# A change to a kernel

A Trainium2 kernel in raw Bass for eight cores. Each change is traced through the code before it is run; then its result is given, and at the end why.

## The inputs

From the reference program:

~~~python
D_MODEL = 1024
BATCH = 1
SEQ = 512
DEPTH = 1
CHUNK = 64
EPS = 1e-6
NEG_INF = -1e30
SSD_EXPAND = 2
D_SSD = SSD_EXPAND * D_MODEL
SSD_HEAD_DIM = 64
SSD_HEADS = D_SSD // SSD_HEAD_DIM
SSD_GROUPS = 4
SSD_STATE = 128
CONV_K = 4
CONV_DIM = D_SSD + 2 * SSD_GROUPS * SSD_STATE
ATTN_HEAD_DIM = 64
ATTN_HEADS = D_MODEL // ATTN_HEAD_DIM
ATTN_KV_HEADS = 4
ROPE_DIM = ATTN_HEAD_DIM // 4
ROPE_THETA = 500000.0
IDX_HEADS = 8
IDX_DIM = 64
DSA_MAX_TOPK = 256
QBLOCK = 128
IN_SIZES = (D_SSD, CONV_DIM, SSD_HEADS,
            ATTN_HEADS * ATTN_HEAD_DIM, ATTN_KV_HEADS * ATTN_HEAD_DIM, ATTN_KV_HEADS * ATTN_HEAD_DIM,
            IDX_HEADS * IDX_DIM, IDX_DIM, IDX_HEADS,
            D_MODEL, D_MODEL)
IN_DIM = sum(IN_SIZES)
PEER_HEADS = 8
PEER_TOPK = 16
N_KEYS = 128
N_EXPERTS = N_KEYS * N_KEYS
PEER_DKEY = 128
PEER_BLOCK = 128
kernel_name = "hybrid_ssd_dsa_peer_adaln_block"
~~~

The reference program's inputs, by name, type and shape, before any split over the cores:

~~~text
x: float32 [1, 512, 1024]
c: float32 [1, 1024]
positions: int32 [1, 512]
w_ada: float32 [1, 1024, 6144]
b_ada: float32 [1, 6144]
g_norm1: float32 [1, 1024]
g_norm2: float32 [1, 1024]
w_in: float32 [1, 1024, 9320]
conv_w: float32 [1, 4, 3072]
conv_b: float32 [1, 3072]
dt_bias: float32 [1, 32]
a_log: float32 [1, 32]
d_skip: float32 [1, 32]
g_ssd: float32 [1, 2048]
q_norm_g: float32 [1, 64]
k_norm_g: float32 [1, 64]
w_ssd_br: float32 [1, 2048, 1024]
w_attn_br: float32 [1, 1024, 1024]
w_out: float32 [1, 1024, 1024]
w_peer_q: float32 [1, 1024, 1024]
peer_subkeys: float32 [1, 8, 2, 128, 64]
peer_u: float32 [1, 16384, 1024]
peer_v: float32 [1, 16384, 1024]
~~~

## The kernel

This version passes the check below. Parts that the changes do not touch are left out, as marked.

~~~python
from contextlib import ExitStack
from itertools import islice
import numpy as np
import concourse.bass as bass
from concourse import mybir
P = 128
CORES = 8
T, D = 512, 1024
OWN = T // CORES
OWN0 = T - OWN
NT, NK = T // P, D // P
EPS = 1e-6
BIG = 1e30
SSD_H, SSD_P, SSD_G, SSD_N = 32, 64, 4, 128
D_SSD = SSD_H * SSD_P
NY = D_SSD // P
GH = SSD_H // SSD_G
NX = (D_SSD + 2 * SSD_G * SSD_N) // P
CONV_K = 4
AH, KVH, DH = 16, 4, 64
HH = AH // 2
IH = 8
TOPK = 128
ROT = 8
ROPE_THETA = 500000.0
PH, PK, NKEYS = 8, 16, 128
QH = PH // 2
C_Z, C_XS, C_B, C_C, C_DT = 0, 2048, 4096, 4608, 5120
C_Q, C_K, C_QI, C_KI, C_WI, C_G = 5152, 6176, 6688, 7200, 7264, 7272
NSMALL = SSD_H + DH + IH
CW = 512
UW = 1024
RING = 8
AC = 512
THIRD = 2 * D
SLOTS = QH * PK
TWO_PI = 2 * np.pi
C1 = 6.28125
C2 = float(np.float32(int((TWO_PI - C1) * 2 ** 21) / 2 ** 21))
C3 = float(np.float32(TWO_PI - C1 - C2))
MAGIC = 12582912.0
PI_F = 3.1415925
OWN_PRODUCTS = ("z0", "z1", "gs", "ga")
ROW_TILES = (3, 8, 12)
ROW_BLOCKS = (("U", 0), ("U", 1), ("V", 0), ("U", 2), ("V", 1), ("U", 3), ("V", 2), ("V", 3))
GATHERS = [(n, PK * j + i) for n, j in ROW_BLOCKS for i in range(PK)]
GATHER_AT = {g: i for i, g in enumerate(GATHERS)}
FIRST_ROUNDS = 6
ATTN0 = 6
TP_BANK = (2, 3, 4, 5, 6, 4, 5, 6, 7)
OUT_UNITS = [(n, j) for n in range(2) for j in (0, 2, 1, 3)]
def unit_names():
    u = []
    for k in range(NK // 2):
        u += [("ada0", 4 * k + i) for i in range(4)] + [("kv", k)]
    rows = iter([("row", j) for j in range(4 * NK)])
    tiles = iter([("b", j) for j in range(4)] + [(f"xs{b}", j) for b in range(SSD_G) for j in range(4)])
    u += [("qi", j) for j in range(4)] + [next(tiles)] + [("q", j) for j in range(4)] + [next(tiles)] + [("q", j) for j in range(4, 8)]
    u += [("c", 0), ("c", 1), next(tiles), ("c", 2), ("c", 3), next(tiles), next(tiles), next(rows), next(tiles), next(rows)]
    for t in range(NY):
        own = OWN_PRODUCTS[t // 4]
        u += list(islice(tiles, 1)) + [(own, 2 * (t % 4)), (own, 2 * (t % 4) + 1)] + list(islice(rows, 2))
    u += [("br_a", j) for j in range(8)] + [("br_s", j) for j in range(16)]
    u += [("out", 4 * n + j) for n, j in OUT_UNITS] + [("pq", j) for j in range(8)]
    return u
SIDE = [("br_a", 7), ("out", OUT_UNITS[0][1]), ("out", OUT_UNITS[1][1])]
ALL_UNITS = unit_names()
KV_UNITS = [u for u in ALL_UNITS if u[0] == "kv"]
UNITS = [u for u in ALL_UNITS if u not in SIDE and u not in KV_UNITS]
UNIT_AT = {n: i for i, n in enumerate(UNITS)}
VEC_ORDER = {u: i for i, u in enumerate(u for u in UNITS if u[0] == "ada0")}
ROW_ORDER = {u: i for i, u in enumerate(u for u in UNITS if u[0] == "row")}
SPLIT = {u: i for i, u in enumerate(u for u in UNITS if u[0] == "b" or u[0].startswith("xs"))}
PE_UNITS = [u for u in ALL_UNITS if u not in SPLIT and u not in VEC_ORDER and u not in ROW_ORDER and u not in KV_UNITS]
LAST = {u[0]: u for u in PE_UNITS}
PE_ORDER = {u: i for i, u in enumerate(u for u in PE_UNITS if LAST[u[0]] != u)}
PACK = (("b_ada", 2 * NK), ("g1", NK), ("conv_w", NX * CONV_K), ("conv_b", NX), ("dt_bias", SSD_H), ("a_log", SSD_H),
        ("d_skip", SSD_H), ("q_g", DH), ("k_g", DH), ("mask_t", NT), ("pos", NT + 1), ("mask", T))
PACK_AT = [(n, sum(w for _, w in PACK[:i]), w) for i, (n, w) in enumerate(PACK)]
PACK_W = sum(w for _, w in PACK)
class Steps:
    def __init__(self, eng, sem):
        self.eng, self.sem, self.n = eng, sem, 0
    def __call__(self, ins):
        ins.then_inc(self.sem, 1)
        self.n += 1
        return ins
    def wait(self, behind=0):
        if self.n > behind:
            self.eng.wait_ge(self.sem, self.n - behind)
def build(nc, A):
    F, R, U32, I32 = mybir.dt.float32, mybir.dt.float32r, mybir.dt.uint32, mybir.dt.int32
    ALU, ACT, AX = mybir.AluOpType, mybir.ActivationFunctionType, mybir.AxisListType
    BASE = 16512
    KB = 1024
    def at(name, shape, kb, dt=F):
        return nc.alloc_sbuf_tensor_at(name, shape, dt, offset=BASE + int(kb * KB))
    cpos = [64 * KB]
    def const(name, shape, dt=F):
        n = 4 * int(np.prod(shape[1:]))
        t = nc.alloc_sbuf_tensor_at(name, shape, dt, offset=BASE + cpos[0])
        cpos[0] += (n + 31) // 32 * 32
        assert cpos[0] <= 85 * KB, name
        return t
    hTh, hTl = at("hTh", [P, NK, T], 0, R), at("hTl", [P, NK, T], 16, R)
    ring = at("ring", [P, RING, UW], 32)
    ident, ones, tri, after = const("ident", [P, P]), const("ones", [P, P]), const("tri", [P, P]), const("after", [P, P])
# ... lines 108 to 110 left out
    mod, cT = const("mod", [P, NK, 2]), const("cT", [P, NK])
# ... lines 112 to 123 left out
    wi = const("wi", [P, IH // 2])
    side0 = nc.alloc_sbuf_tensor_at("side0", [P, UW], F, offset=BASE + cpos[0])
    dt, ad, w_small = const("dt", [P, NT, SSD_H]), const("ad", [P, NT, SSD_H]), const("w_small", [P, NK, NSMALL])
    sm = const("sm", [P, 96])
    xT = at("xT", [P, NK, T], 85)
    kvw = at("kvw", [P, len(KV_UNITS), UW], 182)
    acc = at("acc", [P, 2, AC // 2], 133)
    cTz = at("cTz", [P, NK, 32], 143)
    xsq = at("xsq", [P, NK, T], 101)
    rms = at("rms", [P, 2, T], 149)
    xdec = at("xdec", [P, NT, CW], 85)
    btok = at("btok", [P, NT, SSD_G, SSD_N], 101)
    bT = at("bT", [P, SSD_G, T], 109)
    cacc, xsl = at("cacc", [P, 2, T], 93), at("xsl", [P, 2, T], 97)
    yT = at("yT", [P, NY, OWN], 125)
    rows1 = at("rows1", [P, 2, CW], 129)
    gt1, sh2 = rows1[:, 0], rows1[:, 1]
    whi = at("whi", [P, 2, UW], 117, R)
    wlo = [at("wlo0", [P, UW], 137, R), at("wlo1", [P, UW], 145, R)]
    ada = at("ada", [P, UW], 133)
    st = at("st", [P, CW], 141)
    mT = at("mT", [P, SSD_H, OWN], 149)
    kk = at("kk", [P, NT, KVH + 1, DH], 157)
    qq = at("qq", [P, HH + IH // 2, DH], 162)
    vt = at("vt", [P, NT, KVH * DH], 165)
    kT = at("kT", [P, 2, T], 169)
    kiT = at("kiT", [P, T], 175)
    qT = at("qT", [P, HH // 2, P], 173)
    qiT = at("qiT", [P, 2, P], 177)
    mb = at("mb", [P, T], 180)
    y = at("y", [P, D_SSD // 2], 182)
    z = at("z", [P, D_SSD // 2], 186)
    rr = at("rr", [P, SSD_H, OWN], 182)
    gs, ga = at("gs", [P, CW], 190), at("ga", [P, CW], 192)
    attn = at("attn", [P, HH * DH], 194)
    ctok = at("ctok", [P, CW], 192)
    cacC = at("cacC", [P, SSD_G, OWN], 190)
    adz = at("adz", [P, 2 * NT - 1, SSD_H], 143)
    cC = at("cC", [P, SSD_G, OWN], 206)
    cbm = at("cbm", [P, SSD_G, OWN], 192)
    hsq = at("hsq", [P, NT * KVH + HH, DH], 196)
    rot = at("rot", [P, 4, 32, ROT], 202)
    spl = at("spl", [P, 4, P], 141)
    rl = at("rl", [P, 4, T], 149)
    sco, work = at("sco", [P, T], 196), at("work", [P, T], 198)
    selm, eqm, cum = at("selm", [P, T], 200), at("eqm", [P, T], 202), at("cum", [P, T], 204)
    pm, pexp, pts = at("pm", [P, 2, T], 196), at("pexp", [P, 2, T], 200), at("pts", [P, 2, NT, P], 109)
    ytmp, ysq = at("ytmp", [P, CW], 204), at("ysq", [P, CW], 204)
    rows2 = at("rows2", [P, 4, CW], 157)
    sc2, gt2, g2, xh = (rows2[:, i] for i in range(4))
    attnT = at("attnT", [P, 4, P], 194)
    side = [at("side1", [P, UW], 175), side0, at("side2", [P, UW], 113)]
    mg, mgt, mgT = at("mg", [P, CW], 173), at("mgt", [P, CW], 175), at("mgT", [P, 4, P], 178)
    x1, h2h, h2T = at("x1", [P, CW], 165), at("h2h", [P, CW], 167), at("h2T", [P, 4, P], 169)
    x1sq = at("x1sq", [P, CW], 171)
    subk = at("subk", [P, PH, NKEYS], 149)
    pq, pqT = at("pq", [P, CW], 171), at("pqT", [P, QH, P], 173)
    sc = at("sc", [P, QH, 2, NKEYS], 182)
    h2 = at("h2", [P, D], 186)
    cand, eqa = at("cand", [P, PK, PK], 190), at("eqa", [P, PK, PK], 191)
    v8, i8 = at("v8", [P, QH, 2, PK], 193), at("i8", [P, QH, 2, PK], 193.5, U32)
    if8 = at("if8", [P, QH, 2, PK], 197.5)
    sv, ci = at("sv", [P, QH, PK], 194.25), at("ci", [P, QH, PK], 194.5, U32)
    cab, cabf = at("cab", [P, 2, 8], 194.75, U32), at("cabf", [P, 2, 8], 195)
    sel, idxf = at("sel", [P, 2, 8], 195.25), at("idxf", [P, SLOTS], 195.5)
    idx = at("idx", [P, SLOTS], 196, U32)
    gsm = at("gsm", [P, QH, 4], 196.25)
    gex, dots, gel, coef = (at(n, [P, SLOTS], 196.5 + 0.25 * i) for i, n in enumerate(("gex", "dots", "gel", "coef")))
    place = at("place", [P, 8, OWN], 198)
    outh = at("outh", [P, CW], 200)
    row_kb = [4 * i for i in range(8)] + [85 + 4 * i for i in range(11)] + [32 + 4 * i for i in range(RING)]
    rows = [at(f"row{i}", [P, D], kb) for i, kb in enumerate(row_kb)]
    NB, OVER_RING = len(row_kb), len(row_kb) - RING
    ctx = ExitStack()
    with ctx:
        bank = [ctx.enter_context(nc.psum_tensor(f"bank{i}", [P, 512], F)) for i in range(8)]
        def sem(name):
            return ctx.enter_context(nc.semaphore(name))
# ... lines 202 to 210 left out
        late_in, row_mm, row_out, row_added = sem("late_in"), sem("row_mm"), sem("row_out"), sem("row_added")
# ... lines 212 to 222 left out
        cb_done, m_done, w_done = sem("cb_done"), sem("m_done"), sem("w_done")
        tp_done, tp_out = sem("tp_done"), sem("tp_out")
# ... lines 225 to 228 left out
        pt_out, pv_done, attn_done = sem("pt_out"), sem("pv_done"), sem("attn_done")
# ... lines 230 to 237 left out
        idx_ready, side_in, gexp_done, dot_done = sem("idx_ready"), sem("side_in"), sem("gexp_done"), sem("dot_done")
# ... lines 239 to 241 left out
        N_LATE = 3
        product_done = {"qi": (qi_done, 1), "q": (q_done, 1), "c": (c_done, 1),
                        "br_s": (brs_done, 2), "br_a": (bra_done, 1), "out": (o_done, 1)}
        for b, name in enumerate(OWN_PRODUCTS):
            product_done[name] = (own_done, b + 1)
        def unit(u):
            if u in KV_UNITS:
                return kvw[:, u[1]]
            return side[SIDE.index(u)][:] if u in SIDE else ring[:, UNIT_AT[u] % RING]
        def wait_unit(eng, u):
            if u in SIDE:
                eng.wait_ge(side_in, 16 * len(SIDE))
                return
            if u in KV_UNITS:
                eng.wait_ge(x_in[u[1]], 32)
                return
            i = UNIT_AT[u]
            eng.wait_ge(unit_in[i % RING], 16 * (i // RING + 1))
        def lo_hi(t, h):
            return t[64 * h:64 * h + 64]
        @block.sync
        def _(sp):
            sp.dma_start(cT[:], A["cT"]).then_inc(c_in, 16)
            def load(i):
                if i >= RING:
                    old = UNITS[i - RING]
                    if old in VEC_ORDER:
                        sp.wait_ge(ada_used, VEC_ORDER[old] + 1)
                    elif old in ROW_ORDER:
                        sp.wait_ge(row_added, ROW_ORDER[old] + 1)
                    elif old in SPLIT:
                        sp.wait_ge(w_lo, SPLIT[old] + 1)
                    elif old in PE_ORDER:
                        sp.wait_ge(unit_used, PE_ORDER[old] + 1)
                    else:
                        sp.wait_ge(*product_done[old[0]])
                sp.dma_start(ring[:, i % RING], A["units"][i]).then_inc(unit_in[i % RING], 16)
            x3 = A["xT"].rearrange("p (k t) -> p k t", k=NK)
            for k in range(0, NK, 2):
                sp.dma_start(xT[:, k:k + 2], x3[:, k:k + 2]).then_inc(x_in[k // 2], 16)
            for i in range(4):
                load(i)
            sp.dma_start(pack[:], A["pack"]).then_inc(first_in, 16)
            def load_kv(j):
                sp.wait_ge(x_in[j], 16)
                sp.dma_start(kvw[:, j], A["kv"][j]).then_inc(x_in[j], 16)
            load_kv(0)
            early = UNIT_AT["ada0", 2 * NK - 1] + 1
            for i in range(4, early):
                load(i)
                if i % 4 == 3:
                    load_kv(i // 4)
            sp.dma_start(w_small[:], A["w_small"].rearrange("p (k c) -> p k c", k=NK)).then_inc(small_in, 16)
            for i in range(early, len(UNITS)):
                if UNITS[i] == ("z0", 0):
                    sp.wait_ge(tp_out, 5)
                    sp.dma_start(gssd[:], A["g_ssd"]).then_inc(late_in, 16)
                    sp.dma_start(rows1[:], A["rows1"].rearrange("p (r c) -> p r c", r=2)).then_inc(late_in, 16)
                    sp.dma_start(rows2[:], A["rows2"].rearrange("p (r c) -> p r c", r=4)).then_inc(late_in, 16)
                if UNITS[i] == ("xs2", 0):
                    sp.wait_ge(tp_out, 9)
                    sp.wait_ge(ix_done, 4)
                    sp.wait_ge(cb_done, 1)
                    sp.wait_ge(w_done, 1)
                    for n, u in enumerate(SIDE):
                        sp.dma_start(side[n][:], A["side"][n]).then_inc(side_in, 16)
                if UNITS[i] == ("pq", 0):
                    sp.wait_ge(y_out, SSD_G)
                    sp.dma_start(subk[:], A["subkeys"].rearrange("p (h n) -> p h n", n=NKEYS)).then_inc(subk_in, 16)
                load(i)
            sp.wait_ge(out_made, 1)
            sp.dma_start(A["out"], outh[:]).then_inc(out_done, 16)
            sp.wait_ge(out_done, 16)
        @block.gpsimd
        def _(pool):
            step = Steps(pool, pool_step)
            for t, v in ((eps, EPS), (ident, 0.0), (ones, 1.0), (tri, 1.0), (after, 1.0), (fold, 0.0)):
                step(pool.memset(t[:], v))
            step(pool.iota(iota16[:], [[1, PK]], base=0, channel_multiplier=0, allow_small_or_imprecise_dtypes=True))
            step.wait()
            step(pool.affine_select(out=ident[:], in_=ident[:], compare_op=ALU.not_equal, fill=1.0, base=0,
                                    pattern=[[-1, P]], channel_multiplier=1))
            step(pool.affine_select(out=tri[:], in_=tri[:], compare_op=ALU.is_ge, fill=0.0, base=0,
# ... lines 325 to 327 left out
            for off in (0, 64, -64):
                step.wait()
                step(pool.affine_select(out=fold[:], in_=fold[:], compare_op=ALU.not_equal, fill=1.0, base=off,
                                        pattern=[[-1, P]], channel_multiplier=1))
            step.wait()
            pool.sem_inc(consts_made, 1)
            def low_part(u):
                m = SPLIT[u]
                pool.wait_ge(w_hi, m + 1)
                pool.tensor_tensor(wlo[m % 2][:], unit(u), whi[:, m % 2].bitcast(F), ALU.subtract).then_inc(w_lo, 1)
            for u in UNITS:
                if u in SPLIT:
                    low_part(u)
                elif u in ROW_ORDER:
                    row, k = u[1] // NK, u[1] % NK
                    if k == 0:
                        wait_unit(pool, u)
                        if row:
                            pool.wait_ge(row_mm, row)
                        else:
                            pool.wait_ge(mod_mm, NK // 2)
                        pool.tensor_scalar(ada[:], unit(u), cT[:, 0:1], 0.0, ALU.mult, ALU.add).then_inc(row_added, 1)
                    else:
                        pool.wait_ge(row_scaled, ROW_ORDER[u] - row)
                        pool.wait_ge(row_added, ROW_ORDER[u])
                        pool.tensor_tensor(ada[:], ada[:], unit(u), ALU.add).then_inc(row_added, 1)
            for n, (table, s) in enumerate(GATHERS):
                if table == "U" and s % 8 == 0:
                    pool.wait_ge(idx_ready, s // 8 + 1)
                if n == OVER_RING:
                    pool.wait_ge(pq_done, QH)
                if n >= NB:
                    freed, old = GATHERS[n - NB]
                    if freed == "U":
                        pool.wait_ge(dot_done, old + 1)
                    else:
                        pool.wait_ge(row_used, old + 1)
                pool.indirect_dma_start(out=rows[n % NB][:], out_offset=None, in_=A[table],
                                        in_offset=bass.IndirectOffsetOnAxis(ap=idx[:, s:s + 1], axis=0)
                                        ).then_inc(row_in[n % NB], 16)
        @block.scalar
        def _(act):
            step = Steps(act, act_step)
            act.wait_ge(c_in, 16)
            act.activation(cT[:], cT[:], ACT.Silu).then_inc(cond_done, 1)
            for k in range(NK):
                if k % 2 == 0:
# ... lines 375 to 380 left out
            def high_part(u):
                m = SPLIT[u]
                wait_unit(act, u)
                if m >= 2:
                    act.wait_ge(tile_done, m - 1)
                elif m:
                    act.wait_ge(kv_done, NK // 2 - 1 + NT)
                else:
                    act.wait_ge(kv_done, NK // 2 - 1)
                act.activation(whi[:, m % 2], unit(u), ACT.Copy).then_inc(w_hi, 1)
            tile_unit = list(SPLIT)
            def kv_high(j):
                wait_unit(act, ("kv", j))
                if j >= 2:
                    act.wait_ge(kv_done, j - 1)
                act.activation(whi[:, j % 2], unit(("kv", j)), ACT.Copy).then_inc(kv_hi, 1)
            for n in range(NK // 2):
                act.wait_ge(ada_used, 4 * n + 4)
# ... lines 399 to 426 left out
            act.wait_ge(qi_done, 1)
            act.activation(qq[:, HH:].rearrange("p h d -> p (h d)"), bank[5][:, 0:256], ACT.Copy).then_inc(qi_out, 1)
            act.activation(wi[:], bank[5][:, 256:260], ACT.Copy, scale=float(IH ** -0.5)).then_inc(qi_out, 1)
            act.wait_ge(sp_dve, 1)
# ... lines 431 to 434 left out
            def first_tap(n):
                m = NY + n if n < 4 else n - 4
                act.wait_ge(tile_done, n + 1)
                if n >= 2:
                    act.wait_ge(silu_done, n - 1)
                act.activation(cacc[:, n % 2], bank[n % 2][:], ACT.Identity, scale=convw[:, m, 3:4],
                               bias=convb[:, m:m + 1]).then_inc(tile_first, 1)
                if 0 < n < len(tile_unit) - 2:
                    high_part(tile_unit[n + 2])
            def silu(n):
                act.wait_ge(conv_done, n + 1)
                if n >= 6:
                    act.wait_ge(xt_done, n - 5)
                act.activation(bT[:, n] if n < 4 else xsl[:, n % 2], cacc[:, n % 2], ACT.Silu).then_inc(silu_done, 1)
            tp_dst = [kT[:, 0], kT[:, 1], kiT[:], qT[:].rearrange("p j c -> p (j c)"), qiT[:].rearrange("p j c -> p (j c)")]
            tp_dst += [btok[:, k].rearrange("p g n -> p (g n)") for k in range(NT)]
            def tp_evac(n):
                act.wait_ge(tp_done, n + 1)
                w = 256 if n == 4 else 512
                act.activation(tp_dst[n], bank[TP_BANK[n]][:, 0:w], ACT.Copy).then_inc(tp_out, 1)
# ... lines 455 to 458 left out
            act.wait_ge(q_done, 1)
            act.activation(qq[:, 0:HH].rearrange("p h d -> p (h d)"), bank[6][:], ACT.Copy).then_inc(q_out, 1)
            act.wait_ge(mean_done, 2)
            act.activation(sm[:, 48:56], sm[:, 16:24], ACT.Sqrt).then_inc(root_done, 1)
# ... lines 463 to 485 left out
            for h in range(2):
                act.activation(lo_hi(eacs, h), lo_hi(bank[3], h)[:, 96 + 16 * h:112 + 16 * h], ACT.Exp).then_inc(suf_exp, 1)
            silu(3)
            def scaled_row(j):
                if j % NK:
                    wait_unit(act, ("row", j))
                    act.activation(unit(("row", j)), unit(("row", j)), ACT.Copy, scale=cT[:, j % NK:j % NK + 1]).then_inc(row_scaled, 1)
            scaled_row(1)
            act.wait_ge(ixs_done, 1)
# ... lines 495 to 498 left out
            def state_copy(g):
                act.wait_ge(st_done, g + 1)
                if g:
                    act.wait_ge(yo_done, g)
                act.activation(st[:], bank[5][:], ACT.Copy).then_inc(st_out, 1)
            def y_square(g):
                p0 = slice(64 * (g // 2), 64 * (g // 2) + 64)
                act.wait_ge(yz_done, g + 1)
                if g:
                    act.wait_ge(ysq_done, g)
                act.activation(ysq[p0], y[p0, CW * (g % 2):CW * (g % 2) + CW], ACT.Square,
                               accum_out=sm[p0, 64 + g:65 + g]).then_inc(ysq_done, 1)
            def y_sqrt(g):
                p0 = slice(64 * (g // 2), 64 * (g // 2) + 64)
                act.wait_ge(ysq_done, g + 1)
                act.activation(sm[p0, 72 + g:73 + g], sm[p0, 64 + g:65 + g], ACT.Sqrt, scale=1.0 / CW, bias=eps[p0]).then_inc(root_done, 1)
            def y_transposed(g):
                act.wait_ge(yt_done, g + 1)
                act.activation(yT[:, 4 * g:4 * g + 4].rearrange("p j t -> p (j t)"), bank[6][:, 0:256], ACT.Copy).then_inc(yt_out, 1)
            def own_product(i):
                dst = (z[:, 0:CW], z[:, CW:], gs[:], ga[:])[i]
                act.wait_ge(own_done, i + 1)
                act.activation(dst, bank[3][:], ACT.Silu if i < 2 else ACT.Sigmoid).then_inc(own_out, 1)
            for t in range(NY):
# ... lines 523 to 536 left out
                first_tap(4 + t)
                if t == 1:
                    for n in range(5, 9):
                        tp_evac(n)
                if 0 <= a < HH:
                    act.wait_ge(pt_done, a + 1)
                    if a >= 2:
                        act.wait_ge(pv_done, a - 1)
                    act.activation(pts[:, a % 2].rearrange("p t c -> p (t c)"), bank[4][:], ACT.Copy).then_inc(pt_out, 1)
                if t >= 5 and t % 4 == 1:
                    state_copy((t - 5) // 4)
                silu(4 + t)
                for j in range(2 * t + 2, min(2 * t + 4, 4 * NK)):
                    scaled_row(j)
                if t >= 6 and t % 4 == 2:
                    y_sqrt((t - 6) // 4)
                if t >= 7 and t % 4 == 3:
                    y_transposed((t - 7) // 4)
            own_product(3)
            state_copy(3)
            y_square(3)
            y_sqrt(3)
            y_transposed(3)
            for i in range(2):
                act.wait_ge(quarters_done, 2 + i)
# ... lines 562 to 585 left out
            def best_exp(j):
                act.wait_ge(idx_ready, 2 * j + 2)
                act.activation(gex[:, PK * j:PK * j + PK], sv[:, j], ACT.Exp, bias=gsm[:, j, 0:1],
                               accum_out=gsm[:, j, 1:2]).then_inc(gexp_done, 1)
            def gelu(j):
                act.wait_ge(dot_done, PK * j + PK)
                act.activation(gel[:, PK * j:PK * j + PK], dots[:, PK * j:PK * j + PK], ACT.Gelu).then_inc(gelu_done, 1)
            def places(j):
                act.wait_ge(coef_done, j + 1)
                for s in range(PK * j, PK * j + PK):
                    if s >= 8:
                        act.wait_ge(row_used, s - 7)
                    act.activation(place[:, s % 8], fold[:, 0:OWN], ACT.Copy, scale=coef[:, s:s + 1]).then_inc(placed, 1)
# ... lines 599 to 606 left out
        def _(dve):
            step = Steps(dve, dve_step)
            def do(ins):
                step(ins)
                step.wait()
            def normalise(k):
                step(dve.tensor_tensor(xT[:, k], xT[:, k], rms[:, 1], ALU.mult))
            def kv_low(j):
                dve.wait_ge(kv_hi, j + 1)
                dve.tensor_tensor(wlo[j % 2][:], unit(("kv", j)), whi[:, j % 2].bitcast(F), ALU.subtract).then_inc(kv_lo, 1)
            def h_tiles(n):
                ks = slice(2 * n, 2 * n + 2)
# ... lines 619 to 624 left out
                def shifted(k):
                    dve.scalar_tensor_tensor(xT[:, k], mask[:], mod[:, k, 0:1], xT[:, k], ALU.mult, ALU.add).then_inc(h_ready, 1)
                def low(k):
                    dve.wait_ge(h_hi, k + 1)
                    dve.tensor_tensor(hTl[:, k], xT[:, k], hTh[:, k].bitcast(F), ALU.subtract).then_inc(h_lo, 1)
# ... lines 630 to 643 left out
            dve.wait_ge(cond_done, 1)
            dve.tensor_copy(cTz[:, :, 0:1], cT[:].unsqueeze(2)).then_inc(cond_done, 1)
            for k in range(0, NK, 2):
                dve.wait_ge(sq_done, k + 2)
# ... lines 648 to 674 left out
            NKH = NT * KVH
# ... lines 676 to 734 left out
            def conv(n):
                m = NY + n if n < 4 else n - 4
                dve.wait_ge(tile_first, n + 1)
                for k in range(1, CONV_K):
                    ins = dve.scalar_tensor_tensor(cacc[:, n % 2, k:], bank[n % 2][:, 0:T - k], convw[:, m, 3 - k:4 - k],
                                                   cacc[:, n % 2, k:], ALU.mult, ALU.add)
                    if k < CONV_K - 1:
                        do(ins)
                    else:
                        ins.then_inc(conv_done, 1)
            def index_scores():
                for n in range(4):
                    dve.wait_ge(rl_done, n + 1)
                    if n == 0:
                        ins = dve.tensor_scalar(sco[:], rl[:, 0], wi[:, 0:1], None, ALU.mult)
                    else:
                        ins = dve.scalar_tensor_tensor(sco[:], rl[:, n], wi[:, n:n + 1], sco[:], ALU.mult, ALU.add)
                    do(ins)
                dve.sem_inc(ixs_done, 1)
            def index_mask():
                dve.wait_ge(fold_done, 1)
                do(dve.tensor_tensor(sco[:], bank[6][:], mask[:], ALU.mult))
                dve.sem_inc(ixm_done, 1)
            def index_floor():
                do(dve.tensor_scalar(work[:], mask[:], -1.0, BIG, ALU.add, ALU.mult))
                do(dve.tensor_tensor(sco[:], sco[:], work[:], ALU.add))
# ... lines 761 to 777 left out
            def threshold():
                for h in range(2):
                    step(dve.tensor_copy(lo_hi(other, h), lo_hi(best, 1 - h)[:, ::-1]))
                step.wait()
                do(dve.tensor_tensor(other[:, 1:], best[:, 0:TOPK - 1], other[:, 1:], ALU.min))
                do(dve.tensor_reduce(sm[:, 7:8], work[:, T // 2 + TOPK - 1:], AX.X, ALU.max))
            def select():
                do(dve.tensor_scalar(selm[:], sco[:], sm[:, 7:8], 0.0, ALU.is_gt, ALU.add, accum_out=sm[:, 8:9]))
                do(dve.tensor_scalar(eqm[:], sco[:], sm[:, 7:8], None, ALU.is_equal))
                do(dve.tensor_tensor_scan(cum[:], eqm[:], eqm[:], 0.0, ALU.add, ALU.max))
                do(dve.tensor_scalar(sm[:, 9:10], sm[:, 8:9], -1.0, float(TOPK), ALU.mult, ALU.add))
            def select_rest():
                do(dve.scalar_tensor_tensor(cum[:], cum[:], sm[:, 9:10], eqm[:], ALU.is_le, ALU.mult))
                do(dve.tensor_tensor(selm[:], selm[:], cum[:], ALU.add))
                do(dve.tensor_scalar(mb[:], selm[:], -1.0, BIG, ALU.add, ALU.mult))
                do(dve.tensor_scalar(eqm[:], mask[:], -1.0, BIG, ALU.add, ALU.mult))
                do(dve.tensor_tensor(mb[:], mb[:], eqm[:], ALU.min))
            def mod_row(row, b, n):
                dve.wait_ge(row_mm, n)
                dve.tensor_tensor(row[:], bank[b][:], row[:], ALU.add).then_inc(row_out, 1)
            conv(0)
            dve.wait_ge(q_out, 1)
# ... lines 800 to 826 left out
            def own_pairs():
                dve.wait_ge(cb_done, 1)
                do(dve.tensor_tensor(cbm[64:128], bank[2][64:128, P:P + SSD_G * OWN].rearrange("p (g l) -> p g l", g=SSD_G),
                                     tri[64:128, 64:128].unsqueeze(1).to_broadcast([64, SSD_G, OWN]), ALU.mult))
                for g in range(SSD_G):
                    dve.wait_ge(seg_exp, g + 1)
                    m8 = mT[64:128, GH * g:GH * g + GH]
                    dve.tensor_tensor(m8, m8, cbm[64:128, g].unsqueeze(1).to_broadcast([64, GH, OWN]), ALU.mult).then_inc(m_done, 1)
# ... lines 835 to 851 left out
            def group(g):
                p0 = slice(64 * (g // 2), 64 * (g // 2) + 64)
                return p0, slice(CW * (g % 2), CW * (g % 2) + CW), [sm[p0, c + g:c + g + 1] for c in (64, 68, 72, 76)]
            def y_in(g):
                p0, c, _ = group(g)
                q = g % 2
                dve.wait_ge(yo_done, g + 1)
                do(dve.tensor_tensor(ytmp[p0].rearrange("p (h d) -> p h d", d=SSD_P), bank[5][p0].rearrange("p (h d) -> p h d", d=SSD_P),
                                     eacs[p0, GH * q:GH * q + GH].unsqueeze(2).to_broadcast([64, GH, SSD_P]), ALU.mult))
                do(dve.tensor_tensor(ytmp[p0], bank[6][p0], ytmp[p0], ALU.add))
                do(dve.tensor_tensor(y[p0, c], y[p0, c], ytmp[p0], ALU.add))
                dve.sem_inc(y_out, 1)
                dve.wait_ge(own_out, q + 1)
                dve.tensor_tensor(y[p0, c], y[p0, c], z[p0, c], ALU.mult).then_inc(yz_done, 1)
            def y_norm(g):
                p0, c, (ss, ms, rt, rs) = group(g)
                dve.wait_ge(root_done, g + 4)
                do(dve.reciprocal(rs, rt))
                dve.wait_ge(late_in, 16 * N_LATE)
                dve.scalar_tensor_tensor(y[p0, c], y[p0, c], rs, gssd[p0, c], ALU.mult, ALU.mult).then_inc(yn_done, 1)
            def attention_out():
                dve.wait_ge(exp_done, HH)
                do(dve.reciprocal(sm[:, 32:40], sm[:, 24:32]))
                dve.wait_ge(pv_done, HH)
                dve.tensor_tensor(attn[:].rearrange("p (e j d) -> p e j d", e=2, j=4), bank[7][:].rearrange("p (e j d) -> p e j d", e=2, j=4),
                                  sm[:, 32:40].rearrange("p (j e) -> p e j", e=2).unsqueeze(3).to_broadcast([P, 2, 4, DH]),
                                  ALU.mult).then_inc(attn_done, 1)
# ... lines 879 to 933 left out
            def best_of(j, b):
                for e in range(2):
                    step(dve.max(v8[:, j, e, 8 * b:8 * b + 8], sc[:, j, e]))
                step.wait()
                for e in range(2):
                    step(dve.max_index(i8[:, j, e, 8 * b:8 * b + 8], v8[:, j, e, 8 * b:8 * b + 8], sc[:, j, e]))
                step.wait()
                step(dve.tensor_copy(if8[:, j, :, 8 * b:8 * b + 8], i8[:, j, :, 8 * b:8 * b + 8]))
            def sums(j, n):
                c = cand[:].rearrange("p a b -> p (a b)")[:, 0:n * n]
                do(dve.tensor_tensor(c.rearrange("p (a b) -> p a b", a=n), v8[:, j, 0, 0:n].unsqueeze(2).to_broadcast([P, n, n]),
                                     v8[:, j, 1, 0:n].unsqueeze(1).to_broadcast([P, n, n]), ALU.add))
                return c
            def pick(j, b, row, n, bits):
                o = slice(8 * b, 8 * b + 8)
                do(dve.max(sv[:, j, o], row))
# ... lines 950 to 963 left out
            def choose_first(j):
                dve.wait_ge(sc_out, 2 * j + 2)
                best_of(j, 0)
                pick(j, 0, sums(j, 8), 8, 3)
            def choose_rest(j):
                for e in range(2):
                    step(dve.match_replace(sc[:, j, e], v8[:, j, e, 0:8], sc[:, j, e], -3e38))
                step(dve.tensor_scalar(gsm[:, j, 0:1], sv[:, j, 0:1], -1.0, None, ALU.mult))
                step.wait()
                best_of(j, 1)
                row = sums(j, PK)
                do(dve.match_replace(row, sv[:, j, 0:8], row, -3e38))
                pick(j, 1, row, PK, 4)
            def choose(j):
                choose_first(j)
                choose_rest(j)
            def products(j):
                if j == 0:
                    dve.wait_ge(h2_out, 2)
                for s in range(PK * j, PK * j + PK):
                    n = GATHER_AT["U", s]
                    dve.wait_ge(row_in[n % NB], 16 * (n // NB + 1))
                    r = rows[n % NB][:]
                    dve.tensor_tensor_reduce(out=r, in0=r, in1=h2[:], scale=1.0, scalar=0.0, op0=ALU.mult, op1=ALU.add,
                                             accum_out=dots[:, s:s + 1]).then_inc(dot_done, 1)
            def weights(j):
                c = slice(PK * j, PK * j + PK)
                dve.wait_ge(gexp_done, j + 1)
                do(dve.reciprocal(gsm[:, j, 2:3], gsm[:, j, 1:2]))
                dve.wait_ge(gelu_done, j + 1)
                dve.scalar_tensor_tensor(coef[:, c], gel[:, c], gsm[:, j, 2:3], gex[:, c], ALU.mult, ALU.mult).then_inc(coef_done, 1)
# ... lines 995 to 1007 left out
            do(dve.tensor_tensor(outh[:], bank[2][:], gt2[:], ALU.mult))
            dve.tensor_tensor(outh[:], outh[:], x1[:], ALU.add).then_inc(out_made, 1)
        @block.tensor
        def _(pe):
            pe.wait_ge(consts_made, 1)
            for k in range(0, NK, 2):
                pe.wait_ge(sq_pair, k // 2 + 1)
                ins = pe.matmul(bank[7][:], ones[:], xsq[:, k], start=(k == 0), stop=(k == NK - 2))
            ins.then_inc(ssq_done, 1)
            def mod_row(r, b):
                pe.wait_ge(row_added, NK * (r + 1))
                for h in range(2):
                    ins = pe.matmul(lo_hi(bank[b], h), ones[:, 0:64], ada[:, CW * h:CW * h + CW], start=True, stop=True)
                ins.then_inc(row_mm, 1)
            def free(name, j, ins):
                ins.then_inc(product_done[name][0] if LAST[name] == (name, j) else unit_used, 1)
            def pair(name, j, units, lhs, b, width=CW):
                wait_unit(pe, (name, j))
                n = UW // (2 * width)
                w = unit((name, j)).rearrange("p (k h c) -> p k h c", k=n, h=2)
                for a in range(n):
                    k = n * (j % units) + a
                    for h in range(2):
                        ins = pe.matmul(lo_hi(b, h)[:, 0:width], lhs(k), w[:, a, h], start=(k == 0), stop=(k == n * units - 1))
                free(name, j, ins)
            own = lambda k: h_last[:, k, P - OWN:]
            def ada_unit(n, i):
                wait_unit(pe, ("ada0", 4 * n + i))
                w = unit(("ada0", 4 * n + i)).rearrange("p (f k c) -> p f k c", f=2, k=2)
                for f in range(2):
                    for k in range(2):
                        r = 64 * f + 32 * k
                        ins = pe.matmul(bank[5 + n % 2][r:r + 32, 0:AC // 2], cTz[:, 2 * i + f], w[:, f, k], start=(i == 0), stop=(i == 3))
                ins.then_inc(ada_used, 1)
            def ada_group(n):
                if n >= 2:
                    pe.wait_ge(mod_out, n - 1)
                for i in range(4):
                    ada_unit(n, i)
            def mod_cols(n):
                pe.wait_ge(ada_out, n + 1)
                for i in range(2):
                    ins = pe.transpose(bank[5 + n % 2][:, AC // 2 + i * P:AC // 2 + i * P + P], acc[:, n % 2, i * P:i * P + P], ident[:])
                ins.then_inc(mod_mm, 1)
# ... lines 1052 to 1099 left out
            def tile(n):
                if n >= 2:
                    pe.wait_ge(conv_done, n - 1)
                if n == 0:
                    pe.wait_ge(h_lo, NK)
                pe.wait_ge(w_lo, n + 1)
                hi, lo = (w.rearrange("p (k c) -> p k c", k=NK) for w in (whi[:, n % 2], wlo[n % 2][:]))
                for k in range(NK):
                    for i, (w, a) in enumerate(((hi, hTh), (hi, hTl), (lo, hTh))):
                        ins = pe.matmul(bank[n % 2][:], w[:, k], a[:, k], start=(k == 0 and i == 0), stop=(k == NK - 1 and i == 2))
                ins.then_inc(tile_done, 1)
            def prep_t(n):
# ... lines 1112 to 1120 left out
                else:
                    pe.wait_ge(seg_exp, n - 4)
                    for g in range(SSD_G):
                        ins = pe.transpose(o[:, g * P:(g + 1) * P], bT[:, g, (n - 5) * P:(n - 4) * P], ident[:])
                ins.then_inc(tp_done, 1)
            pe.wait_ge(kv_out, 2 * NT)
            tile(0)
# ... lines 1128 to 1161 left out
            pe.wait_ge(ixs_done, 1)
            pe.matmul(bank[6][:], fold[:], sco[:], start=True, stop=True).then_inc(fold_done, 1)
            pe.wait_ge(ad_done, 1)
            for u in range(NT):
# ... lines 1166 to 1173 left out
            for g in range(SSD_G):
                pe.matmul(bank[4 + g][64:128, :], after[64:128, 64:128], rr[64:128, GH * g:GH * g + GH].rearrange("p h l -> p (h l)"),
                          start=True, stop=True).then_inc(seg_done, 1)
            def x_t(n):
                pe.wait_ge(silu_done, 4 + n + 1)
                if n:
                    pe.wait_ge(xt_out, n)
                else:
                    pe.wait_ge(m_done, 1)
                for t in range(NT):
                    ins = pe.transpose(bank[2][:, t * P:(t + 1) * P], xsl[:, n % 2, t * P:(t + 1) * P], ident[:])
                ins.then_inc(xt_done, 1)
            def state(g):
                pe.wait_ge(xt_out, 4 * g + 4)
                if g:
                    pe.wait_ge(y_out, g)
                else:
                    pe.wait_ge(tp_out, 9)
                for t in range(NT):
                    n = 64 if t == 3 else P
                    ins = pe.matmul(bank[5][:], btok[0:n, t, g], xdec[0:n, t], start=(t == 0), stop=(t == NT - 1))
                ins.then_inc(st_done, 1)
            def y_mm(g):
                pe.wait_ge(st_out, g + 1)
                pe.wait_ge(m_done, g + 1)
                pe.wait_ge(row_out, min(g, 2) + 1)
                if g:
                    pe.wait_ge(yt_out, g)
                o5, o6 = lo_hi(bank[5], g // 2), lo_hi(bank[6], g // 2)
                pe.matmul(o5, cC[:, g], st[:], start=True, stop=True)
                for q in range(GH):
                    ins = pe.matmul(o6[:, q * SSD_P:(q + 1) * SSD_P], mT[64:128, GH * g + q],
                                    xdec[64:128, 3, q * SSD_P:(q + 1) * SSD_P], start=True, stop=True)
                ins.then_inc(yo_done, 1)
            def y_t(g):
                p0 = slice(64 * (g // 2), 64 * (g // 2) + 64)
                pe.wait_ge(yn_done, g + 1)
                for f in range(4):
                    c = CW * (g % 2) + P * f
                    ins = pe.transpose(bank[6][:, OWN * f:OWN * f + OWN], y[p0, c:c + P], ident[p0, p0])
                ins.then_inc(yt_done, 1)
            def scores(n):
                if n:
                    pe.wait_ge(pt_out, n)
                else:
                    pe.wait_ge(tp_out, 9)
                e = slice(64 * (n % 2), 64 * (n % 2) + 64)
                for h in range(2):
                    ins = pe.matmul(lo_hi(bank[4], h), qT[e, n // 2, 64 * h:64 * h + 64], kT[e, h], start=True, stop=True)
                ins.then_inc(s_done, 1)
            def weights_t(n):
                pe.wait_ge(exp_done, n + 1)
                for t in range(NT):
                    ins = pe.transpose(bank[4][:, t * P:(t + 1) * P], pexp[:, n % 2, t * P:(t + 1) * P], ident[:])
                ins.then_inc(pt_done, 1)
            def values(n):
                pe.wait_ge(pt_out, n + 1)
                e, j = n % 2, n // 2
                for h in range(2):
                    o = lo_hi(bank[7], h)[:, (4 * e + j) * DH:(4 * e + j + 1) * DH]
                    kv = 2 * h + e
                    for t in range(NT):
                        ins = pe.matmul(o, pts[:, n % 2, t, 64 * h:64 * h + 64], vt[:, t, kv * DH:(kv + 1) * DH],
                                        start=(t == 0), stop=(t == NT - 1))
                ins.then_inc(pv_done, 1)
            def quarters(o, src, js=range(4)):
                for j in js:
                    ins = pe.transpose(o[:, j * P:(j + 1) * P], src[:, j * P:(j + 1) * P], ident[:])
                ins.then_inc(quarters_done, 1)
            def by_quarter(x):
                return lambda k: x[:, k % 4, 64 * (k // 4):64 * (k // 4) + 64]
            for t in range(NY):
# ... lines 1246 to 1249 left out
                if t == 0:
# ... lines 1251 to 1253 left out
                    for i in range(SSD_G):
                        ins = pe.matmul(bank[2][64:128, P + i * OWN:P + (i + 1) * OWN], bT[:, i, OWN0:T], cC[:, i], start=True, stop=True)
                    ins.then_inc(cb_done, 1)
                if t == 1:
                    for n in range(5, 9):
# ... lines 1259 to 1265 left out
                if t and t % 4 == 0:
                    pe.wait_ge(own_out, t // 4)
                for j in (2 * (t % 4), 2 * (t % 4) + 1):
                    pair(OWN_PRODUCTS[t // 4], j, 8, own, bank[3])
                if t >= 7 and t % 4 == 3:
                    y_t((t - 7) // 4)
                if t in ROW_TILES:
                    if t == ROW_TILES[0]:
                        pe.wait_ge(tp_out, 9)
                    else:
                        pe.wait_ge(yt_out, t // 4 - 1)
                    mod_row(ROW_TILES.index(t), 6)
                if 0 <= a < HH:
                    values(a)
                if t >= 5 and t % 4 == 1:
                    y_mm(g)
                if a == HH:
                    pe.wait_ge(attn_done, 1)
                    quarters(bank[4], attn)
            pe.wait_ge(quarters_out, 1)
            pe.wait_ge(conv_done, 19)
            for j in range(4):
                pair("br_a", j, 8, by_quarter(attnT), bank[0])
            x_t(15)
            for j in range(4, 8):
                pair("br_a", j, 8, by_quarter(attnT), bank[0])
            state(3)
            def br_s(j, parts):
                wait_unit(pe, ("br_s", j))
                w = unit(("br_s", j)).rearrange("p (h c) -> p h c", h=2)
                for i in parts:
                    for h in range(2):
                        ins = pe.matmul(lo_hi(bank[1 + i], h)[:, 0:256], yT[:, j], w[:, h, 256 * i:256 * i + 256], start=(j == 0), stop=(j == 15))
                if 1 in parts:
                    free("br_s", j, ins)
                return ins
            pe.wait_ge(yt_out, 3)
            pe.wait_ge(conv_done, 20)
            for j in range(3):
                br_s(j, (0, 1))
            y_mm(3)
            for j in range(3, 10):
                br_s(j, (0, 1))
            y_t(3)
            for j in range(10, 12):
                br_s(j, (0, 1))
            pe.wait_ge(yt_out, 4)
            for j in range(12, 16):
                ins = br_s(j, (0,))
            ins.then_inc(brs_done, 1)
            for j in range(12, 16):
                br_s(j, (1,))
            pe.wait_ge(own_out, 4)
            pe.wait_ge(mg_done, 1)
            quarters(bank[5], mg, (0, 1))
            mod_row(3, 7)
            pe.wait_ge(mg_done, 2)
            quarters(bank[3], mg, (2, 3))
            for n, j in OUT_UNITS:
                if n == 0:
                    pe.wait_ge(quarters_out, 2 if j == 0 else 3)
                pair("out", 4 * n + j, 4, by_quarter(mgT), bank[(6, 4)[n]], 256)
            pe.wait_ge(x1_sq, 2)
            pe.matmul(bank[3][:, 0:1], fold[:], sm[:, 80:81], start=True, stop=False)
            pe.matmul(bank[3][:, 0:1], fold[:], sm[:, 81:82], start=False, stop=True).then_inc(ss2_done, 1)
            def query(j, i):
                wait_unit(pe, ("pq", 2 * j + i))
                w = unit(("pq", 2 * j + i)).rearrange("p (k h c) -> p k h c", k=4, h=2)
                for a in range(4):
                    k = 4 * (a // 2) + 2 * i + a % 2
                    for h in range(2):
                        ins = pe.matmul(lo_hi(bank[j], h)[:, 0:P], by_quarter(h2T)(k), w[:, a, h], start=(k == 0), stop=(k == NK - 1))
                if i:
                    ins.then_inc(pq_done, 1)
            def query_t(j):
                pe.wait_ge(pq_out, j + 1)
                pe.transpose(bank[4 + j % 2][:, 0:P], pq[:, j * P:(j + 1) * P], ident[:]).then_inc(pqt_done, 1)
            def key_scores(j):
                pe.wait_ge(pqt_out, j + 1)
                if j:
                    pe.wait_ge(sc_out, 2 * j)
                for e in range(2):
                    k = slice(64 * e, 64 * e + 64)
                    for h in range(2):
                        ins = pe.matmul(lo_hi(bank[6 + e], h)[:, 0:NKEYS], pqT[k, j, 64 * h:64 * h + 64], subk[k, QH * h + j],
                                        start=True, stop=True)
                ins.then_inc(sc_done, 1)
# ... lines 1353 to 1382 left out
def lay_out(inp):
# ... lines 1384 to 1386 left out
    def block(w):
        return [w[256 * j:256 * j + 256].reshape(2, P, CW).transpose(1, 0, 2).reshape(P, UW) for j in range(NK // 2)]
    def tiles(w):
        return [w[:, P * j:P * j + P].reshape(NK, P, P).transpose(1, 0, 2).reshape(P, UW) for j in range(4)]
    def pair(lo, hi):
        width = lo.shape[1]
        n = UW // (2 * width)
        w = np.stack([lo, hi], axis=1)
        return [w[n * P * j:n * P * (j + 1)].reshape(n, P, 2, width).transpose(1, 0, 2, 3).reshape(P, UW)
                for j in range(w.shape[0] // (n * P))]
    def halves(w):
        n = w.shape[1] // 2
        return pair(w[:, :n], w[:, n:])
# ... lines 1400 to 1437 left out
        at = np.zeros(T, pos.dtype)
# ... lines 1439 to 1441 left out
        own = np.concatenate([at[OWN0:], at[OWN0:]])
# ... lines 1443 to 1448 left out
def kernel(**inputs):
    import concourse.bacc as bacc
    from concourse.bass_utils import run_bass_kernel_spmd
    maps = lay_out(inputs)
    nc = bacc.Bacc("TRN2", target_bir_lowering=False, num_devices=CORES)
    aps = {n: nc.dram_tensor(n, v.shape, mybir.dt.from_np(v.dtype), kind="ExternalInput").ap() for n, v in maps[0].items()}
    aps["out"] = nc.dram_tensor("out", (P, CW), mybir.dt.float32, kind="ExternalOutput").ap()
    build(nc, aps)
    r = run_bass_kernel_spmd(nc, maps, core_ids=list(range(CORES)))
    outs = [r.results[c]["out"].reshape(2, OWN, CW).transpose(1, 0, 2).reshape(OWN, D) for c in range(CORES)]
    return np.ascontiguousarray(np.concatenate(outs))[None]
~~~

## The check

Each version is built for the chip and then run in the instruction-level simulator with its race detector on. The run must end, and the outputs must be finite and agree with the reference within bounds. A version can fail by a data race, a semaphore race, a deadlock, NaN or inf, wrong values, a read of memory that it has not written, or a refusal by the build. The simulator fills memory that was never written with NaN and refuses most reads of bytes that still belong to an earlier tile.

## Change 1, to the kernel above

~~~diff
--- before.py
+++ after.py
@@ -42,6 +42,8 @@
 PI_F = 3.1415925
 OWN_PRODUCTS = ("z0", "z1", "gs", "ga")
 ROW_TILES = (3, 8, 12)
+ROWS_IN = (2, 2, 2, 1, 1, 3, 2, 3, 2, 3, 3, 3, 3, 0, 0, 0)
+ROWS_TO = [2 + sum(ROWS_IN[:t]) for t in range(NY + 1)]
 ROW_BLOCKS = (("U", 0), ("U", 1), ("V", 0), ("U", 2), ("V", 1), ("U", 3), ("V", 2), ("V", 3))
 GATHERS = [(n, PK * j + i) for n, j in ROW_BLOCKS for i in range(PK)]
 GATHER_AT = {g: i for i, g in enumerate(GATHERS)}
@@ -59,11 +61,12 @@
     u += [("c", 0), ("c", 1), next(tiles), ("c", 2), ("c", 3), next(tiles), next(tiles), next(rows), next(tiles), next(rows)]
     for t in range(NY):
         own = OWN_PRODUCTS[t // 4]
-        u += list(islice(tiles, 1)) + [(own, 2 * (t % 4)), (own, 2 * (t % 4) + 1)] + list(islice(rows, 2))
+        u += list(islice(tiles, 1)) + [(own, 2 * (t % 4)), (own, 2 * (t % 4) + 1)] + list(islice(rows, ROWS_IN[t]))
     u += [("br_a", j) for j in range(8)] + [("br_s", j) for j in range(16)]
     u += [("out", 4 * n + j) for n, j in OUT_UNITS] + [("pq", j) for j in range(8)]
     return u
-SIDE = [("br_a", 7), ("out", OUT_UNITS[0][1]), ("out", OUT_UNITS[1][1])]
+EARLY = [("br_a", 7), ("out", OUT_UNITS[0][1])]
+SIDE = EARLY + [("br_s", j) for j in range(11, 16)]
 ALL_UNITS = unit_names()
 KV_UNITS = [u for u in ALL_UNITS if u[0] == "kv"]
 UNITS = [u for u in ALL_UNITS if u not in SIDE and u not in KV_UNITS]
@@ -140,7 +143,7 @@
     gt1, sh2 = rows1[:, 0], rows1[:, 1]
     whi = at("whi", [P, 2, UW], 117, R)
     wlo = [at("wlo0", [P, UW], 137, R), at("wlo1", [P, UW], 145, R)]
-    ada = at("ada", [P, UW], 133)
+    ada = [at("ada0", [P, UW], 133), at("ada1", [P, UW], 113)]
     st = at("st", [P, CW], 141)
     mT = at("mT", [P, SSD_H, OWN], 149)
     kk = at("kk", [P, NT, KVH + 1, DH], 157)
@@ -172,7 +175,7 @@
     rows2 = at("rows2", [P, 4, CW], 157)
     sc2, gt2, g2, xh = (rows2[:, i] for i in range(4))
     attnT = at("attnT", [P, 4, P], 194)
-    side = [at("side1", [P, UW], 175), side0, at("side2", [P, UW], 113)]
+    side = [at("side1", [P, UW], 175), side0] + [at(f"side{2 + i}", [P, UW], kb) for i, kb in enumerate((109, 165, 169, 196, 200))]
     mg, mgt, mgT = at("mg", [P, CW], 173), at("mgt", [P, CW], 175), at("mgT", [P, 4, P], 178)
     x1, h2h, h2T = at("x1", [P, CW], 165), at("h2h", [P, CW], 167), at("h2T", [P, 4, P], 169)
     x1sq = at("x1sq", [P, CW], 171)
@@ -303,7 +306,11 @@
                     sp.wait_ge(ix_done, 4)
                     sp.wait_ge(cb_done, 1)
                     sp.wait_ge(w_done, 1)
-                    for n, u in enumerate(SIDE):
+                    for n in range(len(EARLY)):
+                        sp.dma_start(side[n][:], A["side"][n]).then_inc(side_in, 16)
+                if UNITS[i] == ("br_a", 2):
+                    sp.wait_ge(pv_done, HH)
+                    for n in range(len(EARLY), len(SIDE)):
                         sp.dma_start(side[n][:], A["side"][n]).then_inc(side_in, 16)
                 if UNITS[i] == ("pq", 0):
                     sp.wait_ge(y_out, SSD_G)
@@ -342,15 +349,18 @@
                     row, k = u[1] // NK, u[1] % NK
                     if k == 0:
                         wait_unit(pool, u)
-                        if row:
-                            pool.wait_ge(row_mm, row)
+                        if row >= 2:
+                            pool.wait_ge(row_mm, row - 1)
+                        elif row:
+                            pool.wait_ge(tp_done, 9)
+                            pool.wait_ge(cb_done, 1)
                         else:
                             pool.wait_ge(mod_mm, NK // 2)
-                        pool.tensor_scalar(ada[:], unit(u), cT[:, 0:1], 0.0, ALU.mult, ALU.add).then_inc(row_added, 1)
+                        pool.tensor_scalar(ada[row % 2][:], unit(u), cT[:, 0:1], 0.0, ALU.mult, ALU.add).then_inc(row_added, 1)
                     else:
                         pool.wait_ge(row_scaled, ROW_ORDER[u] - row)
                         pool.wait_ge(row_added, ROW_ORDER[u])
-                        pool.tensor_tensor(ada[:], ada[:], unit(u), ALU.add).then_inc(row_added, 1)
+                        pool.tensor_tensor(ada[row % 2][:], ada[row % 2][:], unit(u), ALU.add).then_inc(row_added, 1)
             for n, (table, s) in enumerate(GATHERS):
                 if table == "U" and s % 8 == 0:
                     pool.wait_ge(idx_ready, s // 8 + 1)
@@ -546,7 +556,7 @@
                 if t >= 5 and t % 4 == 1:
                     state_copy((t - 5) // 4)
                 silu(4 + t)
-                for j in range(2 * t + 2, min(2 * t + 4, 4 * NK)):
+                for j in range(ROWS_TO[t], ROWS_TO[t + 1]):
                     scaled_row(j)
                 if t >= 6 and t % 4 == 2:
                     y_sqrt((t - 6) // 4)
@@ -1017,7 +1027,7 @@
             def mod_row(r, b):
                 pe.wait_ge(row_added, NK * (r + 1))
                 for h in range(2):
-                    ins = pe.matmul(lo_hi(bank[b], h), ones[:, 0:64], ada[:, CW * h:CW * h + CW], start=True, stop=True)
+                    ins = pe.matmul(lo_hi(bank[b], h), ones[:, 0:64], ada[r % 2][:, CW * h:CW * h + CW], start=True, stop=True)
                 ins.then_inc(row_mm, 1)
             def free(name, j, ins):
                 ins.then_inc(product_done[name][0] if LAST[name] == (name, j) else unit_used, 1)
@@ -1275,6 +1285,8 @@
                     else:
                         pe.wait_ge(yt_out, t // 4 - 1)
                     mod_row(ROW_TILES.index(t), 6)
+                if t == NY - 1:
+                    mod_row(3, 7)
                 if 0 <= a < HH:
                     values(a)
                 if t >= 5 and t % 4 == 1:
@@ -1318,7 +1330,6 @@
             pe.wait_ge(own_out, 4)
             pe.wait_ge(mg_done, 1)
             quarters(bank[5], mg, (0, 1))
-            mod_row(3, 7)
             pe.wait_ge(mg_done, 2)
             quarters(bank[3], mg, (2, 3))
             for n, j in OUT_UNITS:
~~~

### Trace

1. Hunks in diff order.
 - `ROWS_IN`, `ROWS_TO`: new row-unit schedule.
 - `unit_names`: takes `ROWS_IN[t]` rows per trip, which changes `UNITS` order and ring slots.
 - `EARLY`, `SIDE`: seven side units. `br_s` 11..15 leave the ring, `("out", 2)` returns to it.
 - `ada`: two buffers, 133 and 113 KB.
 - `side`: new slots 109, 165, 169, 196, 200.
 - SP: two early side loads at `("xs2", 0)`, five at `("br_a", 2)` behind `pv_done` 8.
 - Pool: new first-row waits on `row_mm`, `tp_done`, `cb_done`; `ada[row % 2]`.
 - ACT: `scaled_row` follows `ROWS_TO`.
 - PE: `ada[r % 2]`; `mod_row(3, 7)` moves to t = 15.

2. Do the row counts close? `ROWS_IN` sums to 2+2+2+1+1+3+2+3+2+3+3+3+3 = 30. With the two rows before the loop this is 32 = 4·NK. `ROWS_TO` is 2, 4, 6, 8, 9, 10, 13, 15, 18, 20, 23, 26, 29, 32, 32, 32, 32. ACT scales exactly the rows that the unit list places at trip t. It skips j = 0, 8, 16, 24, and Pool waits `ROW_ORDER[u] - row`: for j = 9 that is 8, and scaled rows 1..7 and 9 make 8. For j = 31 it is 28, also the total. The counts agree.

3. Are rows ready for each `mod_row`? `mod_row(0)` at t = 3 needs `row_added` 8; row 7 is scaled at t = 2. `mod_row(1)` at t = 8 needs 16; row 15 belongs to t = 7. `mod_row(2)` at t = 12 needs 24; row 23 belongs to t = 10. `mod_row(3)` at t = 15 needs 32; row 31 belongs to t = 12. Each lies at least one trip earlier.

4. Can Pool block that supply? Row 8 (t = 3) waits `tp_done` 9, which PE gives at t = 1, and `cb_done` 1, given at t = 0. Row 16 (t = 7) waits `row_mm` 1 from t = 3. Row 24 (t = 10) waits `row_mm` 2 from t = 8. Before row 24 Pool has already issued `low_part` for tile 16, so PE at t = 8 is not starved. No cycle appears here.

5. Does the ring stall with six units per trip? Tiles 0..5 precede the loop, so trip t holds tile 6+t, two own units and its rows. At t = 10 the list is T, o, o, r, r, r. Eight back from T11 is a row of trip 9 or 10, freed by Pool. Eight back from the first row of t = 11 is the first own unit of t = 10, freed by PE's `pair` at t = 10. ACT at t = 11 has finished `silu(15)` before it asks for that row, and from ACT printed `x_t(n)` needs only `silu_done` n+5. The PE lines at the head of the trip are left out, but PE's own pairs at t = 10 need only `own_out` 2 from earlier. For t = 3, 4, with four units per trip, eight back is trip t-2. After t = 12 come T13 and six own units, then `br_a` 0, whose predecessor by eight is row 31. No wait points forward.

6. Is `ada[1]` at 113..117 KB free at row 8? Overlaps are `xsq` (101..117), the second half of `bT` (109..117), and later gather row 85+28. `bT` groups 2 and 3 are read by the PE transposes, complete at `tp_done` 9, and by the `cb_done` products. Both are waited for before the write. `xsq` was read before ACT wrote `bT`. The old `side2` tenant of 113 is gone. The waits dropped relative to that load, `ix_done` and `w_done`, concern the 175 KB slot (`kiT`, `qiT`) and `side0`'s overlay of `dt`, `ad`, and remain for the early loads.

7. Reuse of `ada`: row 16 overwrites `ada[0]` after `pool.wait_ge(row_mm, row - 1)` = 1, the read by `mod_row(0)`. Row 24 overwrites `ada[1]` after `row_mm` 2. Within a row, `row_added` serialises Pool against itself, which the Trainium skill's GPSIMD engine page asks for when cores cross; this covers it anyway. The 113 KB gather row comes behind `idx_ready`, after the DVE's last `mod_row`.

8. Does moving `mod_row(3, 7)` collide in bank 7? The `a` definition is left out; the printed `ATTN0 = 6` and `if a == HH` suggest t = 14 for the attention quarters. There PE executes `pe.wait_ge(attn_done, 1)`, which follows `attention_out`'s read of bank 7. At t = 15 PE is beyond it. The result then stays in bank 7 until DVE's `mod_row` reads it. Between, PE writes banks 0, 1..2, 3, 4, 5, 6; bank 7 is next written by `quarters` on `h2h`, far behind the use. `row_mm` rises earlier, and DVE's wait for 4 can only pass sooner. The order of the four increments is kept.

9. Sizes of new side slots, 4 KB each. 109..113 is `pts`, and the first half of `bT`. 165..169 is `vt`. 169..173 is `kT`. 196..200 is `pm`, 200..204 is `pexp`. `pv_done` 8 means the last `values` read `pts` and `vt`; it follows `pt_out` 8, hence the transpose of `pexp`, hence the exponent that read `pm`, hence the last scores on `kT`. Earlier index buffers in 196..204 precede attention. `attn`/`attnT` end at 196, and `ytmp`/`ysq` start at 204, so y work is untouched. `qT` starts at 173, `st` at 141.

10. Are those slots overwritten before `br_s` 15 is read? `x1`, `h2h`, `x1sq`, `h2T`, `pq` depend on the out products or later. `idx`, `dots`, `place`, `outh` come later still. `mg` (173) and `mgt` (175) sit above 173; `mgT` overlaps only `side1`, used by `br_a` 7. Gathers into 109 follow `idx_ready`. The DVE block after attention is partly left out, but nothing printed writes there sooner.

11. Does the combined side wait deadlock? `br_a` 7 now waits `side_in` 112. The last five DMAs are issued before `br_a` 2 loads, needing `pv_done` 8 from about t = 13. All own units of t = 13..15 are loaded before that point in `UNITS`. One threshold, the full total, is used by every reader, so partial DMA counts cannot pass it.

12. Release counts. `PE_ORDER` and `LAST` use `ALL_UNITS`, so `br_s` 11..14 still increment `unit_used`, and 15 still gives `brs_done` 2. Tail of `UNITS`: `br_s` 0..10, seven out units, eight `pq`. `("out", 2)` replaces `br_s` 3; `pq` 0 replaces `br_s` 10; `pq` 7 replaces the last out unit and waits `o_done`. PE reaches each without the waiting load. `lay_out` is partly left out; how it packs `side` is not judged.

13. Weighing. Every added wait points backward in PE progress and every new overlay has a closing line. The riskiest access is the late load over `pts`, `vt`, `kT`, `pm` and `pexp`, closed by `sp.wait_ge(pv_done, HH)`; next is `ada[1]` over `bT`, closed by `tp_done` 9 and `cb_done` 1. The forecast is that the version passes, with residual doubt in the unprinted lines.

Verdict before the run: it passes the check (chance of passing: 86 in 100).

### Result

The version passed the check. It also gave the right result on a Trainium2 chip.

## Why change 1 passed

A near version read memory that it had not written, or went out of bounds:

~~~text
RuntimeError: Attempt to read data for sbuf tensor side1_132 (id: 89) accessed memory that's potentially conflicting with
  - mgt_139 (line 100, 
~~~

From that version to this one:

~~~diff
--- before.py
+++ after.py
@@ -66,5 +66,5 @@
     u += [("out", 4 * n + j) for n, j in OUT_UNITS] + [("pq", j) for j in range(8)]
     return u
-EARLY = [("out", OUT_UNITS[0][1]), ("out", OUT_UNITS[1][1])]
+EARLY = [("br_a", 7), ("out", OUT_UNITS[0][1])]
 SIDE = EARLY + [("br_s", j) for j in range(11, 16)]
 ALL_UNITS = unit_names()
~~~

What the near version got wrong is which unit gets `side1`. That tile is 4 KB at 175 KB (175 to 179). `mgt` takes 2 KB at 175, and `mgT` 2 KB at 178. Whatever sits in `side1` must therefore be finished with before the merge writes there.

`EARLY = [("br_a", 7), ("out", OUT_UNITS[0][1])]` puts `br_a` 7 in `side1`. PE reads it before the last `br_s` products. The DVE lines that write `mgt` are left out, so that they follow the `br_a` product is likely, not printed. `("out", 0)` goes to `side0`, clear of the merge buffers.

The near version's only difference is that line. It gave `side1` to `("out", 0)`, which `pair("out", ...)` reads after `pe.wait_ge(quarters_out, 2 ...)`, itself behind `mg_done`. By then `mgt` had taken the bytes, and the message names exactly `side1` and `mgt`. The rule comes from the message: a matmul's read of bytes that another tile now holds is refused.

The five new side overlays (109, 165, 169, 196, 200 KB) are closed by `sp.wait_ge(pv_done, HH)`. The second `ada` at 113 KB is closed by `tp_done` 9 and `cb_done` 1. Dropping those waits was not run.

The trace in hindsight. The forecast was right. Step 10 touches the deciding slot and names `br_a` 7 as its user, but tests only `mgT`. It passes `mgt` as "sit above 173" without noting that 175 to 177 lies inside `side1`, and does not say why `br_a` 7 is safe where an out unit is not.

Step 5 is false in one place: "For t = 3, 4 ... eight back is trip t-2". Row 8, the last unit of t = 3, replaces the tile unit of t = 2, which is trip t-1; `w_lo` frees it, so nothing breaks.

Step 8 rests on the left-out definition of `a`, step 5 on the left-out trip head, and step 10 on left-out DVE lines. The result settles these and the `side` packing in `lay_out` for this version.

To carry over. When units are reassigned among prefetch slots that overlay later buffers, compare each slot's full byte range with every later tenant, and check that the unit's last read comes before that tenant's first write.
